# A change to a kernel

A Trainium2 kernel in Tile. Each change is traced through the code before it is run; then its result is given, and at the end why.

## The inputs

From the reference program:

~~~python
D_MODEL = 2048
BATCH = 1
SEQ = 256
DEPTH = 1
MIX_WIDTH = D_MODEL
ATTN_HEAD_DIM = 128
ATTN_WIDTH = MIX_WIDTH // 2
ATTN_HEADS = ATTN_WIDTH // ATTN_HEAD_DIM
MOBA_BLOCK = 256
MOBA_TOPK = 3
MOBA_QCHUNK = 32
REL_BUCKETS = 32
REL_MAX_DIST = 128
SSM_WIDTH = MIX_WIDTH - ATTN_WIDTH
SSM_HEAD_DIM = 64
SSM_HEADS = SSM_WIDTH // SSM_HEAD_DIM
SSM_GROUPS = 2
SSM_HEADS_PER_GROUP = SSM_HEADS // SSM_GROUPS
SSM_STATE = 128
SSM_CONV = 4
SSM_CHUNK = 128
SSM_CONV_CH = SSM_WIDTH + 2 * SSM_GROUPS * SSM_STATE
IN_COLS = 3 * ATTN_WIDTH + SSM_WIDTH + SSM_CONV_CH + SSM_HEADS
FFN_HIDDEN = 256 * (-(-8 * D_MODEL // (3 * 256)))
FFN_CONV = 3
NORM_EPS = 1e-6
NEG = -1e30
kernel_name = 'hybrid_moba_ssd_convffn'
_drawn_inputs = setup_inputs
def setup_inputs(seed: int = 0) -> dict:
    key = jax.random.key(seed)
    ks = jax.random.split(key, 18)
    f32 = jnp.float32
    def normal(k, shape, scale):
        return jax.random.normal(k, shape, f32) * scale
    def gain(k, width):
        return 1.0 + normal(k, (DEPTH, width), 0.02)
    x = normal(ks[0], (BATCH, SEQ, D_MODEL), 1.0)
    rel_bias = normal(ks[1], (REL_BUCKETS, ATTN_HEADS), 0.5)
    ln_mix_pre = gain(ks[2], D_MODEL)
    w_in = normal(ks[3], (DEPTH, D_MODEL, IN_COLS), D_MODEL ** -0.5)
    ssm_conv_w = normal(ks[4], (DEPTH, SSM_CONV, SSM_CONV_CH), SSM_CONV ** -0.5)
    ssm_conv_b = normal(ks[5], (DEPTH, SSM_CONV_CH), 0.02)
    dt0 = jnp.exp(jax.random.uniform(ks[6], (DEPTH, SSM_HEADS), f32, math.log(1e-3), math.log(1e-1)))
    dt_bias = dt0 + jnp.log(-jnp.expm1(-dt0))
    a_log = jnp.log(jax.random.uniform(ks[7], (DEPTH, SSM_HEADS), f32, 1.0, 16.0))
    d_skip = 1.0 + normal(ks[8], (DEPTH, SSM_HEADS), 0.1)
    ssm_norm_w = gain(ks[9], SSM_WIDTH)
    w_out = normal(ks[10], (DEPTH, MIX_WIDTH, D_MODEL), MIX_WIDTH ** -0.5)
    ln_mix_post = gain(ks[11], D_MODEL)
    ln_ffn_pre = gain(ks[12], D_MODEL)
    w_ffn_up = normal(ks[13], (DEPTH, D_MODEL, 2 * FFN_HIDDEN), D_MODEL ** -0.5)
    ffn_conv_w = normal(ks[14], (DEPTH, FFN_CONV, 2 * FFN_HIDDEN), FFN_CONV ** -0.5)
    ffn_conv_b = normal(ks[15], (DEPTH, 2 * FFN_HIDDEN), 0.02)
    w_ffn_down = normal(ks[16], (DEPTH, FFN_HIDDEN, D_MODEL), FFN_HIDDEN ** -0.5)
    ln_ffn_post = gain(ks[17], D_MODEL)
    return {'x': x, 'rel_bias': rel_bias, 'ln_mix_pre': ln_mix_pre, 'w_in': w_in,
            'ssm_conv_w': ssm_conv_w, 'ssm_conv_b': ssm_conv_b, 'dt_bias': dt_bias, 'a_log': a_log,
            'd_skip': d_skip, 'ssm_norm_w': ssm_norm_w, 'w_out': w_out, 'ln_mix_post': ln_mix_post,
            'ln_ffn_pre': ln_ffn_pre, 'w_ffn_up': w_ffn_up, 'ffn_conv_w': ffn_conv_w,
            'ffn_conv_b': ffn_conv_b, 'w_ffn_down': w_ffn_down, 'ln_ffn_post': ln_ffn_post}
def setup_inputs(seed=0):
    import zlib
    import numpy as np
    out = dict(_drawn_inputs(seed))
    spreads = {}
    factors = {'ssm_norm_w': 3.671,
     'ln_mix_post': 3.532,
     'ln_ffn_pre': 3.511,
     'ffn_conv_b': 3.477,
     'ln_ffn_post': 4.892}
    for name, (base, spread) in spreads.items():
        noise = np.random.default_rng([zlib.crc32(name.encode()), seed]).standard_normal(out[name].shape)
        drawn = base * np.exp(spread * noise) if base else spread * noise
        out[name] = jnp.asarray(drawn.astype(out[name].dtype))
    for name, factor in factors.items():
        out[name] = (out[name] * factor).astype(out[name].dtype)
    return out
~~~

## The kernel

This version passes the check below. Lines that stand in the diff are not repeated here, as marked.

~~~python
from contextlib import ExitStack
import numpy as np
import concourse.bass as bass
import concourse.tile as tile
from concourse import mybir
from concourse._compat import with_exitstack
F32 = mybir.dt.float32
F32R = mybir.dt.float32r
I32 = mybir.dt.int32
AF = mybir.ActivationFunctionType
ALU = mybir.AluOpType
AX = mybir.AxisListType
PSUM = bass.MemoryType.PSUM
DRAM = bass.MemoryType.DRAM
P = 128
D = 2048
S = 256
NT = S // P
KT = D // P
H = 8
SH = 16
SG = 2
FF = 5632
NF = FF // P
HALF = NF // 2
EPS = 1e-6
NEG = -1e30
QSCALE = 128.0 ** -0.5
UE = 1024
# ... lines 30 to 55 stand in the diff
        return self.ready.pop(0)
@with_exitstack
def decoder_layer(ctx, tc, x, xT, win, wdt, wout, wup, wdown, relb, vec, cols, mconv, fconv,
                  consts, onehot, out):
    nc = tc.nc
    ctx.enter_context(nc.allow_non_contiguous_dma(reason="overlapping rows of the bias table"))
    pers = ctx.enter_context(tc.tile_pool(name="pers", bufs=1))
    wp = ctx.enter_context(tc.tile_pool(name="wp", bufs=1))
    acc = ctx.enter_context(tc.tile_pool(name="acc", bufs=4, space=PSUM))
    msc = ctx.enter_context(tc.tile_pool(name="msc", bufs=4, space=PSUM))
    aux = nc.gpsimd.dma_start
    def row_bcast(off, n):
        return bass.AP(tensor=vec.tensor, offset=vec.offset + off, ap=[[0, P], [1, n]])
    def psum(name):
        return msc.tile([P, 512], F32, name=name, tag="m")
    def tok(t):
        return slice(t * P, (t + 1) * P)
    def chunk(c):
# ... lines 74 to 90 stand in the diff
        return mean_rsqrt(a, 1.0 / n)
    def along_tokens(dst, rs):
        ps = psum("prb")
        for t in range(NT):
            nc.tensor.transpose(ps[:, tok(t)], rs[t].to_broadcast([P, P]), ident)
        nc.scalar.copy(dst, ps[:, :S])
    def square_sum(dst, src):
        junk = pers.tile([P, 512], F32, name="junk", tag="junk", bufs=1)
        nc.scalar.activation(junk, src, AF.Square, accum_out=dst)
    def split_evac(dst, k, ts, ps):
        hi, lo = dst[0][:, k, ts], dst[1][:, k, ts]
        nc.scalar.copy(hi, ps)
        nc.vector.tensor_tensor(lo, ps, f32(hi), op=ALU.subtract)
    def split_scaled(dst, k, ts, src, w):
        hi, lo = dst[0][:, k, ts], dst[1][:, k, ts]
        nc.scalar.activation(hi, src, AF.Copy, scale=w)
        nc.vector.scalar_tensor_tensor(lo, src, w, f32(hi), op0=ALU.mult, op1=ALU.subtract)
    def cols_part(ps, w, aT, k, j):
        ah, al = aT
        s = tok(j)
        nc.tensor.matmul(ps, w[0][:, s], ah[:, k, :], start=(k == 0), stop=False)
        nc.tensor.matmul(ps, w[0][:, s], al[:, k, :], start=False, stop=False)
        nc.tensor.matmul(ps, w[1][:, s], ah[:, k, :], start=False, stop=(k == KT - 1))
    def cols_tile(ps, aT):
        for u in range(2):
            w = ws.take()
# ... lines 117 to 122 stand in the diff
            for j in range(8):
                for i, ps in enumerate(pss):
                    cols_part(ps, w[i], aT, u * 8 + j, j)
            for _ in pss:
                ws.fetch()
    def col_psum():
        return acc.tile([P, 512], F32, name="pa", tag="a")[:, :S]
    def chunk_psums():
        return [acc.tile([P, 512], F32, name="pa", tag="a") for _ in range(NT)]
    def rows_part(ps, w, aT, k0, t, first, last):
        ah, al = aT
        for j in range(2):
            s = chunk(j)
            a, b = ah[:, k0 + j, tok(t)], al[:, k0 + j, tok(t)]
            nc.tensor.matmul(ps, a, w[0][:, s], start=(first and j == 0), stop=False)
            nc.tensor.matmul(ps, a, w[1][:, s], start=False, stop=False)
            nc.tensor.matmul(ps, b, w[0][:, s], start=False, stop=(last and j == 1))
    def rows_chunk(pss, aT, kts, first=True, last=True, stagger=0, done=None):
        n = len(kts)
        for i in range(n - stagger):
            w = ws.take()
            for t in range(NT):
                rows_part(pss[t], w, aT, kts[i], t, first and i == 0, last and i == n - 1)
# ... lines 146 to 155 stand in the diff
    ws = Weights(nc, wp, [win[i] for i in range(win.shape[0])]
                 + [wout[i] for i in range(wout.shape[0])]
                 + [w for half in range(2)
                    for w in [wup[half * 88 + i] for i in range(88)]
                    + [wdown[half * 44 + i] for i in range(44)]])
# ... lines 161 to 168 stand in the diff
        mx = mctx.enter_context(tc.tile_pool(name="mx", bufs=1))
        mT = [mx.tile([P, KT, S], F32R, name=f"m{c}") for c in "hl"]
        with ExitStack() as actx:
# ... lines 172 to 230 stand in the diff
            nc.scalar.activation(e, e, AF.Exp)
            nc.vector.tensor_scalar(s1, e, 2.0, None, op0=ALU.add)
            nc.vector.reciprocal(s1, s1)
            nc.vector.tensor_tensor(s1, s1, e, op=ALU.mult)
            nc.vector.tensor_tensor(s2, s1, s1, op=ALU.mult)
            nc.vector.tensor_scalar(q1, s2, 2.0 / 17, 2.0 / 15, op0=ALU.mult, op1=ALU.add)
            for c in (13, 11, 9, 7, 5, 3, 1):
                nc.vector.tensor_tensor(q1, q1, s2, op=ALU.mult)
                nc.vector.tensor_scalar(q1, q1, 2.0 / c, None, op0=ALU.add)
            nc.vector.tensor_tensor(q1, q1, s1, op=ALU.mult)
            nc.vector.scalar_tensor_tensor(dts, dxr, 0.0, q1, op0=ALU.max, op1=ALU.add)
            nc.vector.tensor_tensor(adt, dts, aneg[:, None, :].to_broadcast([P, NT, SH]),
                                    op=ALU.mult)
            acs, nacs = small("acs"), small("nacs")
            dec, eacs = (ax.tile([P, SH], F32, name=n) for n in ("dec", "eacs"))
            pc = psum("pc").rearrange("p (t c) -> p t c", t=4)
            for t in range(NT):
                nc.tensor.matmul(pc[:, t, :SH], tri, adt[:, t, :], start=True, stop=True)
            nc.tensor.matmul(pc[:, 2, :SH], ones.to_broadcast([P, P]), adt[:, 0, :], start=True,
                             stop=True)
            nc.vector.tensor_copy(acs, pc[:, :NT, :SH])
            nc.vector.tensor_scalar(nacs, acs, -1.0, None, op0=ALU.mult)
            nc.vector.tensor_tensor(dec, pc[:, 2, :SH], acs[:, 0, :], op=ALU.subtract)
            nc.scalar.activation(dec, dec, AF.Exp)
            nc.scalar.activation(eacs, acs[:, 1, :], AF.Exp)
            pat = psum("pat")
            for t in range(NT):
                nc.tensor.transpose(pat[:SH, tok(t)], acs[:, t, :], ident)
            acr = ax.tile([SH, S], F32, name="acr")
            nc.vector.tensor_copy(acr, pat[:SH, :S])
            acd = dr.tile([SH, S], F32, name="acd")
            aux(out=acd, in_=acr)
            def conv_mix(f, ps, dst):
                wv = mch[:, f, :]
                u, c, th = (ax.tile([P, S], F32, name="cm" + n, tag="cv", bufs=5) for n in "uct")
                nc.vector.tensor_tensor(u, ps, rbc, op=ALU.mult)
                nc.scalar.activation(c, u, AF.Identity, scale=wv[:, 3:4], bias=wv[:, 4:5])
                for sh in (1, 2, 3):
                    nc.vector.scalar_tensor_tensor(c[:, sh:], u[:, :S - sh], wv[:, 3 - sh:4 - sh],
                                                   c[:, sh:], op0=ALU.mult, op1=ALU.add)
# ... lines 271 to 281 stand in the diff
                    cols_tile(pa, hT)
                if f >= 8:
                    conv_mix(f, pa, bc[:, f - 8, :])
                else:
                    xsT = ax.tile([P, S], F32, name="xsT", tag="cv", bufs=5)
                    conv_mix(f, pa, xsT)
                    px = psum("px")
                    for t in range(NT):
                        nc.tensor.transpose(px[:, tok(t)], xsT[:, tok(t)], ident)
                    for t in range(NT):
                        nc.scalar.copy(xs[t][:, tok(f)], px[:, tok(t)])
                if f == 9:
                    pbt = psum("pbt").rearrange("p (g c) -> p g c", c=P)
                    for g in range(SG):
                        nc.tensor.transpose(pbt[:, g, :], bc[:, g, :P], ident)
                    nc.scalar.copy(btok, pbt[:, :SG, :])
                if f == 11:
                    pcb = psum("pcb").rearrange("p (t g c) -> p t g c", t=NT, g=SG)
                    for t in range(NT):
                        for g in range(SG):
                            nc.tensor.matmul(pcb[:, t, g, :], bc[:, g, tok(t)],
                                             bc[:, 2 + g, tok(t)], start=True, stop=True)
                    nc.scalar.copy(cbT, pcb)
            bv = pers.tile([P, 2, D], F32, name="bv", tag="xt", bufs=1)
            bias = bv[:, 0, :].rearrange("p (h c) -> p h c", h=H)
# ... lines 307 to 313 stand in the diff
            for hh in range(2):
                hank = ax.tile([P, 4, S], F32, name="hank", tag="acsb", bufs=2)
                aux(out=hank, in_=bass.AP(tensor=rd.tensor, offset=rd.offset + hh * 4 * RELW,
                                          ap=[[1, P], [RELW, 4], [1, S]]))
                for i in range(2):
                    pb = psum("pb").rearrange("p (h c) -> p h c", h=2)
                    nc.tensor.matmul(pb, flip, hank[:, 2 * i:2 * i + 2, :], start=True, stop=True)
                    h0 = hh * 4 + i * 2
                    nc.scalar.copy(bias[:, h0:h0 + 2, :], pb)
            def per_head(ap, n):
                return ap[:, :, None].to_broadcast([P, n, 64])
            def heads(ap):
                return ap.rearrange("p (h d) -> p h d", d=64)
            prev = ax.tile([P, SG, 512], F32, name="prev")
            def ssd(t, g):
                hs = slice(g * 8, g * 8 + 8)
                xg = xs[t][:, chunk(g)]
                row = ax.tile([P, 8, P], F32, name="row", tag="acsb", bufs=2)
# ... lines 332 to 340 stand in the diff
                    seg = row[:, b * 4:b * 4 + 4, :]
                    for i in range(4):
                        h = g * 8 + b * 4 + i
                        nc.vector.scalar_tensor_tensor(seg[:, i, :], seg[:, i, :],
# ... lines 345 to 351 stand in the diff
                py = psum("py")
                for i in range(8):
                    nc.tensor.matmul(py[:, i * 64:(i + 1) * 64], mts[i // 4][:, i % 4, :],
# ... lines 355 to 361 stand in the diff
                    nc.scalar.copy(prev[:, g, :], pst)
                else:
                    po = psum("po")
                    nc.tensor.matmul(po, bc[:, 2 + g, tok(1)], prev[:, g, :], start=True,
                                     stop=True)
                    yo = ax.tile([P, 512], F32, name="yo", tag="xc", bufs=2)
                    nc.vector.tensor_tensor(heads(yo), heads(po), per_head(eacs[:, hs], 8),
                                            op=ALU.mult)
                    nc.vector.tensor_tensor(xg, xg, yo, op=ALU.add)
            for g in range(SG):
                for t in range(NT):
                    ssd(t, g)
            for c in range(2):
                pss = chunk_psums()
                rows_chunk(pss, hT, range(0, KT, 2))
                for t in range(NT):
                    y = xs[t][:, chunk(c)]
                    sz = ax.tile([P, 512], F32, name="sz", tag="sz", bufs=2)
                    nc.scalar.activation(sz, pss[t], AF.Tanh, scale=rh[:, t:t + 1])
                    nc.vector.scalar_tensor_tensor(sz, sz, 1.0, pss[t], op0=ALU.add, op1=ALU.mult)
                    nc.vector.scalar_tensor_tensor(y, sz, rh[:, t:t + 1], y, op0=ALU.mult,
                                                   op1=ALU.mult)
                    sg = ax.tile([P, 1], F32, name="sg", tag="sg", bufs=2)
                    square_sum(sg, y)
                    rg = mean_rsqrt(sg, 1.0 / 512)
                    nc.vector.tensor_scalar(y, y, rg, None, op0=ALU.mult)
                    pt = psum("pyt").rearrange("p (j c) -> p j c", c=P)
                    for j in range(4):
                        nc.tensor.transpose(pt[:, j, :], y[:, tok(j)], ident)
                    for j in range(4):
                        k = c * 4 + j
                        split_scaled(mT, 8 + k, tok(t), pt[:, j, :], nw[:, k:k + 1])
            for c in range(2):
                pss = chunk_psums()
                rows_chunk(pss, hT, range(0, KT, 2))
                for t in range(NT):
                    nc.scalar.activation(v[:, t, chunk(c)], pss[t], AF.Copy, scale=rr[:, t:t + 1])
            def attention(h, qT, kT):
                lg = psum("lg")
                nc.tensor.matmul(lg[:, :S], qT[:, tok(1)], kT, start=True, stop=True)
                nc.tensor.matmul(lg[:, S:S + P], qT[:, tok(0)], kT[:, tok(0)], start=True,
                                 stop=True)
                pm = ax.tile([P, 3 * P], F32, name="pm", tag="pm", bufs=3)
                parts = (slice(0, S), slice(S, S + P))
                nc.vector.tensor_tensor(pm[:, :S], lg[:, :S], bias[:, h, :], op=ALU.add)
                nc.vector.tensor_tensor(pm[:, S:], lg[:, S:S + P], bias[:, h, P:], op=ALU.add)
                st = ax.tile([P, 4], F32, name="st", tag="st", bufs=2)
                for i, p in enumerate(parts):
                    nc.vector.tensor_reduce(st[:, i:i + 1], pm[:, p], axis=AX.X, op=ALU.max)
                nc.vector.tensor_scalar(st[:, :2], st[:, :2], -1.0, None, op0=ALU.mult)
                for i, p in enumerate(parts):
                    nc.scalar.activation(pm[:, p], pm[:, p], AF.Exp, bias=st[:, i:i + 1],
                                         accum_out=st[:, 2 + i:3 + i])
                nc.vector.reciprocal(st[:, 2:], st[:, 2:])
                for i, p in enumerate(parts):
                    nc.vector.tensor_scalar(pm[:, p], pm[:, p], st[:, 2 + i:3 + i], None,
                                            op0=ALU.mult)
                pt = psum("ppt")
                for j, i in enumerate((2, 0, 1)):
                    nc.tensor.transpose(pt[:, tok(j)], pm[:, tok(i)], ident)
                pT = ax.tile([P, 3 * P], F32, name="pT", tag="pm", bufs=3)
                nc.scalar.copy(pT, pt[:, :3 * P])
                po = psum("pav")
                nc.tensor.matmul(po[:, :S], v[:, 0, tok(h)], pT[:, :S], start=True, stop=False)
                nc.tensor.matmul(po[:, P:S], v[:, 1, tok(h)], pT[:, S:], start=False, stop=True)
                split_evac(mT, h, slice(0, S), po[:, :S])
            for h in range(H):
                pq = col_psum()
                cols_tile(pq, hT)
                qT = ax.tile([P, S], F32, name="qT", tag="qk", bufs=4)
                nc.vector.scalar_tensor_tensor(qT, pq, QSCALE, rbc, op0=ALU.mult, op1=ALU.mult)
                pk = col_psum()
                cols_tile(pk, hT)
                kT = ax.tile([P, S], F32, name="kT", tag="qk", bufs=4)
                nc.vector.tensor_tensor(kT, pk, rbc, op=ALU.mult)
                attention(h, qT, kT)
        mm = pers.tile([P, NT, D], F32, name="mm", tag="mm", bufs=1)
        xt = pers.tile([P, NT, D], F32, name="xt", tag="xt", bufs=1)
        for t in range(NT):
            aux(out=xt[:, t, :], in_=x[0, tok(t), :])
# ... lines 442 to 447 stand in the diff
            def fn(t, ps):
                square_sum(ss[0][t][:, c:c + 1], ps)
                nc.vector.tensor_tensor(mm[:, t, chunk(c)], ps, wpost[:, chunk(c)], op=ALU.mult)
            return fn
        r2 = []
        def last_post(t, ps):
            post(3)(t, ps)
            r = row_sum_rsqrt(ss[0][t], D)
            for q in range(4):
# ... lines 457 to 468 stand in the diff
        lo, hi = range(8, KT, 2), range(0, 8, 2)
        first = [chunk_psums() for _ in range(2)]
        for c in range(2):
            rows_chunk(first[c], mT, lo, last=False)
        for c in range(2):
# ... lines 474 to 480 stand in the diff
    wpo = fp.tile([P, D], F32, name="wpo")
    aux(out=wpo, in_=row_bcast(V_FFNPOST, D))
    gT = [fp.tile([P, HALF, S], F32R, name=f"g{c}", tag=f"g{c}") for c in "hl"]
    fa = pers.tile([P, NT, D], F32, name="fa", tag="mm", bufs=1)
    rb2 = pers.tile([P, S], F32, name="rb2", tag="rbc", bufs=1)
    def conv_ffn(f, ps):
        wv = fcv[:, f, :]
        u, c = (fp.tile([P, S], F32, name="cf" + n, tag="cf", bufs=8) for n in "uc")
        nc.vector.tensor_tensor(u, ps, rb2, op=ALU.mult)
        nc.scalar.activation(c, u, AF.Identity, scale=wv[:, 2:3], bias=wv[:, 3:4])
        for sh in (1, 2):
            nc.vector.scalar_tensor_tensor(c[:, sh:], u[:, :S - sh], wv[:, 2 - sh:3 - sh],
                                           c[:, sh:], op0=ALU.mult, op1=ALU.add)
        return c
    def fdone(half, c):
        def fn(t, ps):
            f = fa[:, t, chunk(c)]
            if half == 0:
                nc.scalar.copy(f, ps)
                return
            nc.vector.tensor_tensor(f, ps, f, op=ALU.add)
            square_sum(ss[2][t][:, c:c + 1], f)
            nc.vector.tensor_tensor(f, f, wpo[:, chunk(c)], op=ALU.mult)
            if c < 3:
                return
            r = row_sum_rsqrt(ss[2][t], D)
            for q in range(4):
                cs = chunk(q)
                x1 = xt[:, t, cs]
                if q == 1:
                    nc.scalar.activation(fa[:, t, cs], fa[:, t, cs], AF.Copy, scale=r)
                    nc.gpsimd.tensor_tensor(x1, x1, fa[:, t, cs], op=ALU.add)
                else:
                    nc.vector.scalar_tensor_tensor(x1, fa[:, t, cs], r, x1, op0=ALU.mult,
                                                   op1=ALU.add)
                (nc.sync if q % 2 else nc.scalar).dma_start(out=out[0, tok(t), cs], in_=x1)
        return fn
    for half in range(2):
        for i in range(HALF):
            f = half * HALF + i
            pg, pu = col_psum(), col_psum()
            if f == 0:
                cols_pair([pg, pu], h2)
                along_tokens(rb2, r2)
            else:
                cols_tile(pg, h2)
            cg = conv_ffn(f, pg)
            nc.scalar.activation(cg, cg, AF.Gelu_apprx_tanh)
            if f > 0:
                cols_tile(pu, h2)
            cu = conv_ffn(NF + f, pu)
# ... lines 532 to 540 stand in the diff
    a = w.reshape(k // 1024, 8, P, n // P, P)
    return np.ascontiguousarray(a.transpose(3, 0, 2, 1, 4)).reshape(-1, P, UE)
def _rows_units(w):
    k, n = w.shape
    a = w.reshape(k // 256, 2, P, n // 512, 512)
    return np.ascontiguousarray(a.transpose(3, 0, 2, 1, 4)).reshape(n // 512, k // 256, P, UE)
def _one_hot():
    n = np.arange(256)
    nf = np.maximum(n, 1).astype(np.float32)
    large = 16 + (np.log(nf / np.float32(16)) / np.float32(np.log(8.0)) * np.float32(16)).astype(np.int32)
    bucket = np.where(n < 16, n, np.minimum(large, 31))
    oh = np.zeros((33, RELW), np.float32)
    for m in range(RELW):
        d = 255 - m
        oh[bucket[d] if d >= 0 else 32, m] = 1.0
    return oh
def _constants():
    i = np.arange(P)
    c = np.zeros((P, 4, P), np.float32)
    c[i, 0, i] = 1.0
    c[i, 1, P - 1 - i] = 1.0
    c[:, 2, :] = i[:, None] <= i[None, :]
    c[:, 3, :] = np.where(i[:, None] <= i[None, :], 0.0, NEG)
    return c
def kernel(**inputs):
    import concourse.bacc as bacc
    from concourse.bass_utils import run_bass_kernel_spmd
    a = {n: np.asarray(v) for n, v in inputs.items()}
    w_in, w_out, w_up, w_down = (a[n][0] for n in ("w_in", "w_out", "w_ffn_up", "w_ffn_down"))
    def cols(w):
        return _cols_units(w)
    def rows(w):
# ... lines 573 to 580 stand in the diff
    ssm, att = [4, 5, 6, 7], [0, 1, 2, 3]
    wout = np.concatenate([o[0, ssm], o[1, ssm], o[0, att], o[1, att],
# ... lines 583 to 589 stand in the diff
        t = np.concatenate([w[0], b], axis=0)
        return np.ascontiguousarray(t.reshape(t.shape[0], -1, P).transpose(2, 1, 0))
    f4 = np.float32
    arrays = {
        "x": a["x"],
        "xT": np.ascontiguousarray(a["x"][0].reshape(S, KT, P).transpose(2, 1, 0)),
        "win": win,
        "wdt": wdt,
        "wout": wout,
        "wup": wup,
# ... lines 600 to 608 stand in the diff
        "onehot": _one_hot(),
    }
    nc = bacc.Bacc("TRN2", target_bir_lowering=False, num_devices=1)
    args, feed = [], {}
    for name, arr in arrays.items():
        arr = np.ascontiguousarray(arr)
        feed[f"in_{name}_dram"] = arr
        args.append(nc.dram_tensor(f"in_{name}_dram", arr.shape, mybir.dt.from_np(arr.dtype),
                                   kind="ExternalInput").ap())
    args.append(nc.dram_tensor("out_0_dram", (1, S, D), F32, kind="ExternalOutput").ap())
    with tile.TileContext(nc) as tc:
        decoder_layer(tc, *args)
    r = run_bass_kernel_spmd(nc, [feed], core_ids=[0])
    return r.results[0]["out_0_dram"]
~~~

## The check

Each version is built for the chip and then run in the instruction-level simulator with its race detector on. The run must end, and the outputs must be finite and agree with the reference within bounds. A version can fail by a data race, a semaphore race, a deadlock, NaN or inf, wrong values, a read of memory that it has not written, or a refusal by the build. The simulator fills memory that was never written with NaN and refuses most reads of bytes that still belong to an earlier tile. Tile gives a tile its slot at its first write; tiles of one tag take their slots in the order in which the code first writes them, while other ready work may be reordered; a deadlock over slots is found when the kernel is built. The race detector takes semaphore waits and drains, with what follows from them, as order. Queue order serves between TensorE's matmuls and transposes, except in the row-tile case below; on another engine it does not order a compute instruction's write after an earlier compute instruction's read, whatever the distance. It also counts as data races, when nothing orders them, two engines on one PSUM bank and 32-partition quadrant, reads included; two matmuls from different row tiles of one tiling mode into one bank and quadrant; and two Pool instructions in which different Q7 cores both read or both write the same 16 partitions, the cores being counted from each operand's start partition. A wait on an engine's compute instruction covers its earlier compute instructions. Most reads of SBUF or PSUM bytes last written under another tensor's name are refused, padding included.

## Change 1, to the kernel above

~~~diff
--- before.py
+++ after.py
@@ -30,26 +30,32 @@
 RELW = 384
 RAWB = 4
 SPLB = 4
-V_MIXPOST, V_FFNPOST, V_HEADS = 0, D, 2 * D
+C3 = 88 + 24
+V_MIXPOST, V_FFNPRE, V_FFNPOST, V_HEADS = 0, D, 2 * D, 3 * D
 def f32(ap):
     return ap.bitcast(F32)
 class Weights:
     def __init__(self, nc, pool, units):
         self.nc, self.pool, self.units = nc, pool, units
-        self.fetched, self.taken, self.ready = 0, 0, []
+        self.fetched, self.ready, self.place = 0, [], {}
     def fetch(self):
-        if self.fetched == len(self.units):
-            return
         nc = self.nc
-        src = self.units[self.fetched]
-        self.fetched += 1
-        raw = self.pool.tile([P, UE], F32, name="raw", tag="raw", bufs=RAWB)
-        nc.sync.dma_start(out=raw, in_=src)
-        hi = self.pool.tile([P, UE], F32R, name="whi", tag="whi", bufs=SPLB)
-        nc.scalar.copy(hi, raw)
-        lo = self.pool.tile([P, UE], F32R, name="wlo", tag="wlo", bufs=SPLB)
-        nc.vector.tensor_tensor(lo, raw, f32(hi), op=ALU.subtract)
-        self.ready.append((hi, lo))
+        while self.fetched < len(self.units):
+            i = self.fetched
+            self.fetched += 1
+            raw = self.pool.tile([P, UE], F32, name="raw", tag="raw", bufs=RAWB)
+            nc.sync.dma_start(out=raw, in_=self.units[i])
+            own = i in self.place
+            if own:
+                hi, lo = self.place[i]
+            else:
+                hi, lo = (self.pool.tile([P, UE], F32R, name="w" + n, tag="w" + n, bufs=SPLB)
+                          for n in ("hi", "lo"))
+            nc.scalar.copy(hi, raw)
+            nc.vector.tensor_tensor(lo, raw, f32(hi), op=ALU.subtract)
+            self.ready.append((hi, lo))
+            if not own:
+                return
     def take(self):
         while not self.ready:
             self.fetch()
@@ -74,17 +80,15 @@
         return slice(c * 512, (c + 1) * 512)
     def mean_rsqrt(src, inv):
         w = src.shape[-1]
-        a, y, q = (pers.tile([P, w], F32, name="rs" + n, tag=f"rs{n}{w}", bufs=4) for n in "ayq")
+        a, y, q, r = (pers.tile([P, w], F32, name="rs" + n, tag=f"rs{n}{w}", bufs=4)
+                      for n in "ayqr")
         nc.vector.tensor_scalar(a, src, inv, EPS, op0=ALU.mult, op1=ALU.add)
-        nc.vector.tensor_scalar(q.bitcast(I32), a.bitcast(I32), 1, None,
-                                op0=ALU.logical_shift_right)
-        nc.vector.tensor_scalar(y.bitcast(I32), q.bitcast(I32), -1.0, float(0x5F3759DF),
-                                op0=ALU.mult, op1=ALU.add)
-        for _ in range(3):
-            nc.vector.scalar_tensor_tensor(q, y, -0.5, y, op0=ALU.mult, op1=ALU.mult)
-            nc.vector.tensor_tensor(q, q, a, op=ALU.mult)
-            nc.vector.scalar_tensor_tensor(y, q, 1.5, y, op0=ALU.add, op1=ALU.mult)
-        return y
+        nc.gpsimd.tensor_tensor(y, a, mhalf[:, :w], op=ALU.pow)
+        nc.vector.tensor_tensor(q, y, y, op=ALU.mult)
+        nc.vector.tensor_tensor(q, q, a, op=ALU.mult)
+        nc.vector.tensor_scalar(q, q, -0.5, 1.5, op0=ALU.mult, op1=ALU.add)
+        nc.vector.tensor_tensor(r, y, q, op=ALU.mult)
+        return r
     def row_sum_rsqrt(parts, n):
         a = pers.tile([P, 1], F32, name="rsum", tag="rsum", bufs=4)
         nc.vector.tensor_reduce(a, parts, axis=AX.X, op=ALU.add)
@@ -117,6 +121,13 @@
             for j in range(8):
                 cols_part(ps, w, aT, u * 8 + j, j)
             ws.fetch()
+    def cols_group(pss, aT):
+        for u in range(2):
+            for ps in pss:
+                w = ws.take()
+                for j in range(8):
+                    cols_part(ps, w, aT, u * 8 + j, j)
+                ws.fetch()
     def cols_pair(pss, aT):
         for u in range(2):
             w = [ws.take() for _ in pss]
@@ -146,10 +157,14 @@
             ws.fetch()
         tail = [ws.take() for _ in range(stagger)]
         for t in range(NT):
-            for j, w in enumerate(tail):
+            half = stagger // 2
+            order = list(range(stagger)) if t == 0 else (list(range(half, stagger))
+                                                         + list(range(half)))
+            for o, j in enumerate(order):
                 i = n - stagger + j
-                rows_part(pss[t], w, aT, kts[i], t, first and i == 0, last and i == n - 1)
-                if t == NT - 1:
+                rows_part(pss[t], tail[j], aT, kts[i], t, first and n == stagger and o == 0,
+                          last and o == stagger - 1)
+                if t == NT - 1 and j >= half:
                     ws.fetch()
             if done:
                 done(t, pss[t])
@@ -161,8 +176,12 @@
     cst = pers.tile([P, 4, P], F32, name="cst")
     ident, flip, tri, negm = (cst[:, i, :] for i in range(4))
     ones = tri[:, P - 1:P]
-    cw = pers.tile([P, 40], F32, name="cw")
-    lnm, lnf, nw = cw[:, :KT], cw[:, KT:2 * KT], cw[:, 2 * KT:]
+    cw = pers.tile([P, 24], F32, name="cw")
+    lnm, nw = cw[:, :KT], cw[:, KT:]
+    mhalf = pers.tile([P, 2], F32, name="mhalf")
+    nc.vector.memset(mhalf, -0.5)
+    warm = pers.tile([P, 2], F32, name="warm")
+    nc.scalar.activation(warm, mhalf, AF.Exp)
     rbc = pers.tile([P, S], F32, name="rbc", tag="rbc", bufs=1)
     hT = [pers.tile([P, KT, S], F32R, name=f"h{c}", tag="h", bufs=2) for c in "hl"]
     with ExitStack() as mctx:
@@ -172,59 +191,74 @@
             ax = actx.enter_context(tc.tile_pool(name="ax", bufs=1))
             dr = actx.enter_context(tc.tile_pool(name="dr", bufs=1, space=DRAM))
             xr = pers.tile([P, KT, S], F32, name="xr", tag="mm", bufs=1)
-            aux(out=cw, in_=cols)
-            for g, n in ((0, 4), (4, 4), (8, 8)):
+            nc.sync.dma_start(out=cw, in_=cols)
+            def load_x(g, n):
                 nc.sync.dma_start(out=xr[:, g:g + n, :], in_=xT[:, g:g + n, :])
+                for k in range(g, g + n):
+                    split_scaled(hT, k, slice(0, S), xr[:, k, :], lnm[:, k:k + 1])
+            load_x(0, 4)
+            ws.fetch()
+            load_x(4, 4)
+            for _ in range(3):
                 ws.fetch()
-            aux(out=cst, in_=consts)
+            load_x(8, 8)
             hv = ax.tile([P, 3, SH], F32, name="hv")
-            aux(out=hv, in_=row_bcast(V_HEADS, 48))
+            nc.sync.dma_start(out=hv, in_=row_bcast(V_HEADS, 48))
             wdr = ax.tile([P, KT, SH], F32, name="wdr")
-            aux(out=wdr, in_=wdt)
+            nc.sync.dma_start(out=wdr, in_=wdt)
             mch = ax.tile([P, 12, 5], F32, name="mch")
-            aux(out=mch, in_=mconv)
+            nc.sync.dma_start(out=mch, in_=mconv)
+            nc.sync.dma_start(out=cst, in_=consts)
             rb = ax.tile([33, H], F32, name="rb")
             aux(out=rb, in_=relb)
-            oh = ax.tile([33, RELW], F32, name="oh", tag="t4", bufs=2)
+            oh = ax.tile([33, RELW], F32, name="oh", tag="t4", bufs=1)
             aux(out=oh, in_=onehot)
-            for k in range(KT):
-                split_scaled(hT, k, slice(0, S), xr[:, k, :], lnm[:, k:k + 1])
-            for _ in range(SPLB - 3):
-                ws.fetch()
-            pab = [col_psum() for _ in range(2)]
-            cols_pair(pab, hT)
-            pms = [psum("pms") for _ in range(NT)]
+            xs = [ax.tile([P, 1024], F32, name=f"xs{t}") for t in range(NT)]
+            xsq = [xs[i].rearrange("p (k c) -> p k c", c=S) for i in range(2)]
+            pab = [psum("pab")[:, :S] for _ in range(2)] + [col_psum() for _ in range(2)]
+            cols_group(pab, hT)
+            sq = [ax.tile([P, 4, S], F32, name="sq", tag="acsb", bufs=2) for _ in range(2)]
+            for g in range(4):
+                xg = xr[:, g * 4:g * 4 + 4, :]
+                if g < 2:
+                    nc.gpsimd.tensor_tensor(sq[g], xg, xg, op=ALU.mult)
+                else:
+                    nc.gpsimd.tensor_tensor(xsq[g - 2], xg, xg, op=ALU.mult)
+                if g > 0:
+                    s_g = sq[1] if g == 1 else xsq[g - 2]
+                    nc.vector.tensor_tensor(sq[0], sq[0], s_g, op=ALU.add)
+            nc.vector.tensor_tensor(sq[0][:, :2], sq[0][:, :2], sq[0][:, 2:], op=ALU.add)
+            nc.vector.tensor_tensor(sq[0][:, 0], sq[0][:, 0], sq[0][:, 1], op=ALU.add)
             ms = ax.tile([P, NT], F32, name="ms")
-            for g in range(4):
-                sq = ax.tile([P, 4, S], F32, name="sq", tag="acsb", bufs=2)
-                nc.gpsimd.tensor_tensor(sq, xr[:, g * 4:g * 4 + 4, :], xr[:, g * 4:g * 4 + 4, :],
-                                        op=ALU.mult)
-                for j in range(4):
-                    for t in range(NT):
-                        nc.tensor.matmul(pms[t][:, :1], sq[:, j, tok(t)], ones,
-                                         start=(g + j == 0), stop=(g + j == 6))
             for t in range(NT):
-                nc.vector.tensor_copy(ms[:, t:t + 1], pms[t][:, :1])
+                pms = psum("pms")
+                nc.tensor.matmul(pms[:, :1], sq[0][:, 0, tok(t)], ones, start=True, stop=True)
+                nc.vector.tensor_copy(ms[:, t:t + 1], pms[:, :1])
             rr = mean_rsqrt(ms, 1.0 / D)
             along_tokens(rbc, [rr[:, t:t + 1] for t in range(NT)])
+            wd = ax.tile([P, KT, 2, SH], F32R, name="wd")
+            nc.scalar.copy(wd[:, :, 0, :], wdr)
+            nc.vector.tensor_tensor(wd[:, :, 1, :], wdr, f32(wd[:, :, 0, :]), op=ALU.subtract)
             rh = ax.tile([P, NT], F32, name="rh")
             nc.vector.tensor_scalar(rh, rr, 0.5, None, op0=ALU.mult)
             nc.vector.tensor_scalar(mch, mch, 0.5, None, op0=ALU.mult)
-            nc.vector.tensor_tensor(wdr, wdr, lnm[:, :, None].to_broadcast([P, KT, SH]),
-                                    op=ALU.mult)
             aneg = ax.tile([P, SH], F32, name="aneg")
             nc.scalar.activation(aneg, hv[:, 1, :], AF.Exp)
             nc.vector.tensor_scalar(aneg, aneg, -1.0, None, op0=ALU.mult)
             def small(name):
                 return ax.tile([P, NT, SH], F32, name=name)
-            pd = psum("pd").rearrange("p (t c) -> p t c", t=NT)
+            pd = [psum("pd").rearrange("p (i c) -> p i c", c=SH) for _ in range(NT)]
             dxr = small("dxr")
             for t in range(NT):
                 for k in range(KT):
-                    nc.tensor.matmul(pd[:, t, :SH], xr[:, k, tok(t)], wdr[:, k, :],
-                                     start=(k == 0), stop=(k == KT - 1))
+                    nc.tensor.matmul(pd[t][:, :2, :], hT[0][:, k, tok(t)], wd[:, k],
+                                     start=(k == 0), stop=False)
+                    nc.tensor.matmul(pd[t][:, 0, :], hT[1][:, k, tok(t)], wd[:, k, 0, :],
+                                     start=False, stop=(k == KT - 1))
             for t in range(NT):
-                nc.vector.scalar_tensor_tensor(dxr[:, t, :], pd[:, t, :SH], rr[:, t:t + 1],
+                nc.scalar.activation(dxr[:, t, :], pd[t][:, 1, :], AF.Copy)
+                nc.vector.tensor_tensor(dxr[:, t, :], dxr[:, t, :], pd[t][:, 0, :], op=ALU.add)
+                nc.vector.scalar_tensor_tensor(dxr[:, t, :], dxr[:, t, :], rr[:, t:t + 1],
                                                hv[:, 0, :], op0=ALU.mult, op1=ALU.add)
             e, s1, s2, q1, dts, adt = (small(n) for n in ("de", "ds", "dss", "dq", "dts", "adt"))
             nc.vector.scalar_tensor_tensor(e, dxr, -1.0, dxr, op0=ALU.mult, op1=ALU.min)
@@ -271,11 +305,10 @@
                 nc.scalar.activation(th, c, AF.Tanh)
                 nc.vector.scalar_tensor_tensor(dst, th, 1.0, c, op0=ALU.add, op1=ALU.mult)
             bc = ax.tile([P, 4, S], F32, name="bc")
-            xs = [ax.tile([P, 1024], F32, name=f"xs{t}") for t in range(NT)]
             btok = ax.tile([P, SG, P], F32, name="btok")
             cbT = ax.tile([P, NT, SG, P], F32, name="cbT")
             for f in (8, 9, 10, 11, 0, 1, 2, 3, 4, 5, 6, 7):
-                if f in (8, 9):
+                if f >= 8:
                     pa = pab[f - 8]
                 else:
                     pa = col_psum()
@@ -307,7 +340,7 @@
             v = bv[:, 1, :].rearrange("p (t c) -> p t c", t=NT)
             pr = psum("pr")
             nc.tensor.matmul(pr[:H, :RELW], rb, oh, start=True, stop=True)
-            rv = ax.tile([H, RELW], F32, name="rv", tag="t4", bufs=2)
+            rv = ax.tile([H, RELW], F32, name="rv", tag="t4", bufs=1)
             nc.vector.tensor_copy(rv, pr[:H, :RELW])
             rd = dr.tile([H, RELW], F32, name="rd")
             aux(out=rd, in_=rv)
@@ -332,9 +365,9 @@
                 aux(out=row, in_=bass.AP(tensor=acd.tensor, offset=acd.offset + g * 8 * S + t * P,
                                          ap=[[0, P], [S, 8], [1, P]]))
                 xc = ax.tile([P, 512], F32, name="xc", tag="xc", bufs=2)
-                nc.vector.tensor_tensor(heads(xc), heads(xg), per_head(dts[:, t, hs], 8),
+                nc.gpsimd.tensor_tensor(heads(xc), heads(xg), per_head(dts[:, t, hs], 8),
                                         op=ALU.mult)
-                nc.vector.tensor_tensor(heads(xg), heads(xg), per_head(hv[:, 2, hs], 8),
+                nc.gpsimd.tensor_tensor(heads(xg), heads(xg), per_head(hv[:, 2, hs], 8),
                                         op=ALU.mult)
                 mts = []
                 for b in range(2):
@@ -345,7 +378,7 @@
                                                        nacs[:, t, h:h + 1], negm,
                                                        op0=ALU.add, op1=ALU.add)
                     nc.scalar.activation(seg, seg, AF.Exp)
-                    nc.vector.tensor_tensor(seg, seg,
+                    nc.gpsimd.tensor_tensor(seg, seg,
                                             cbT[:, t, g, :][:, None, :].to_broadcast([P, 4, P]),
                                             op=ALU.mult)
                     mts.append(seg)
@@ -355,7 +388,7 @@
                                      xc[:, i * 64:(i + 1) * 64], start=True, stop=True)
                 nc.vector.tensor_tensor(xg, xg, py, op=ALU.add)
                 if t == 0:
-                    nc.vector.tensor_tensor(heads(xc), heads(xc), per_head(dec[:, hs], 8),
+                    nc.gpsimd.tensor_tensor(heads(xc), heads(xc), per_head(dec[:, hs], 8),
                                             op=ALU.mult)
                     pst = psum("pst")
                     nc.tensor.matmul(pst, btok[:, g, :], xc, start=True, stop=True)
@@ -442,6 +475,10 @@
         px = mctx.enter_context(tc.tile_pool(name="px", bufs=1))
         wpost = px.tile([P, D], F32, name="wpost")
         aux(out=wpost, in_=row_bcast(V_MIXPOST, D))
+        lnrow = px.tile([P, D], F32, name="lnrow")
+        aux(out=lnrow, in_=row_bcast(V_FFNPRE, D))
+        own = [px.tile([P, 4, UE], F32R, name=f"own{c}") for c in "hl"]
+        ws.place.update({C3 + i: (own[0][:, i, :], own[1][:, i, :]) for i in range(4)})
         ss = [[pers.tile([P, 4], F32, name=f"ss{n}{t}") for t in range(NT)] for n in range(3)]
         h2 = [pers.tile([P, KT, S], F32R, name=f"h2{c}", tag="h", bufs=2) for c in "hl"]
         def post(c):
@@ -457,12 +494,12 @@
                 x1 = xt[:, t, chunk(q)]
                 nc.vector.scalar_tensor_tensor(x1, mm[:, t, chunk(q)], r, x1, op0=ALU.mult,
                                                op1=ALU.add)
+                hl = px.tile([P, 512], F32, name="hl", tag="hl", bufs=2)
+                nc.gpsimd.tensor_tensor(hl, x1, lnrow[:, chunk(q)], op=ALU.mult)
                 pt = psum("pxt").rearrange("p (j c) -> p j c", c=P)
                 for j in range(4):
-                    nc.tensor.transpose(pt[:, j, :], x1[:, tok(j)], ident)
-                for j in range(4):
-                    k = q * 4 + j
-                    split_scaled(h2, k, tok(t), pt[:, j, :], lnf[:, k:k + 1])
+                    nc.tensor.transpose(pt[:, j, :], hl[:, tok(j)], ident)
+                split_evac(h2, slice(q * 4, q * 4 + 4), tok(t), pt)
             for q in range(4):
                 square_sum(ss[1][t][:, q:q + 1], xt[:, t, chunk(q)])
             r2.append(row_sum_rsqrt(ss[1][t], D))
@@ -474,7 +511,7 @@
             rows_chunk(first[c], mT, hi, first=False, done=post(c))
         both = list(lo) + list(hi)
         rows_chunk(chunk_psums(), mT, both, done=post(2))
-        rows_chunk(chunk_psums(), mT, both, stagger=SPLB, done=last_post)
+        rows_chunk(chunk_psums(), mT, both, stagger=8, done=last_post)
     fp = ctx.enter_context(tc.tile_pool(name="fp", bufs=1))
     fcv = fp.tile([P, 2 * NF, 4], F32, name="fcv")
     aux(out=fcv, in_=fconv)
@@ -532,9 +569,13 @@
             nc.vector.tensor_tensor(cu, cg, cu, op=ALU.mult)
             nc.scalar.copy(gT[0][:, i, :], cu)
             nc.vector.tensor_tensor(gT[1][:, i, :], cu, f32(gT[0][:, i, :]), op=ALU.subtract)
+        if half == 1:
+            own = [pers.tile([P, 4, UE], F32R, name=f"end{c}", tag="h", bufs=2) for c in "hl"]
+            n = len(ws.units) - 8
+            ws.place.update({n + i: (own[0][:, i, :], own[1][:, i, :]) for i in range(4)})
         for c in range(4):
             last = half == 1 and c == 3
-            rows_chunk(chunk_psums(), gT, range(0, HALF, 2), stagger=(SPLB if last else 0),
+            rows_chunk(chunk_psums(), gT, range(0, HALF, 2), stagger=(8 if last else 0),
                        done=fdone(half, c))
 def _cols_units(w):
     k, n = w.shape
@@ -573,8 +614,7 @@
         return _rows_units(w).reshape(-1, P, UE)
     xbc = cols(w_in[:, 4096:5632])
     q, k = (cols(w_in[:, o:o + 1024]).reshape(H, 2, P, UE) for o in (0, 1024))
-    pair = [0, 2, 1, 3]
-    win = np.concatenate([xbc[16:20][pair], xbc[20:], xbc[:16], rows(w_in[:, 3072:4096]), rows(w_in[:, 2048:3072]),
+    win = np.concatenate([xbc[16:24:2], xbc[17:24:2], xbc[:16], rows(w_in[:, 3072:4096]), rows(w_in[:, 2048:3072]),
                           np.stack([q, k], axis=1).reshape(-1, P, UE)])
     wdt = np.ascontiguousarray(w_in[:, 5632:].reshape(KT, P, SH).transpose(1, 0, 2))
     o = _rows_units(w_out)
@@ -583,7 +623,7 @@
                            o[2, ssm + att], o[3, ssm + att]])
     up = cols(w_up).reshape(2, NF, 2, P, UE)
     wup = np.ascontiguousarray(up.transpose(1, 0, 2, 3, 4)).reshape(-1, P, UE)
-    wup[:4] = wup[:4][pair]
+    wup[:4] = wup[[0, 2, 1, 3]]
     d = _rows_units(w_down).reshape(4, 2, HALF // 2, P, UE)
     wdown = np.ascontiguousarray(d.transpose(1, 0, 2, 3, 4)).reshape(-1, P, UE)
     def taps(w, b):
@@ -600,9 +640,9 @@
         "wdown": wdown,
         "relb": np.concatenate([a["rel_bias"], np.full((1, H), NEG, f4)]),
         "vec": np.concatenate([a[n].reshape(-1) for n in
-                               ("ln_mix_post", "ln_ffn_post", "dt_bias", "a_log", "d_skip")]),
+                               ("ln_mix_post", "ln_ffn_pre", "ln_ffn_post", "dt_bias", "a_log", "d_skip")]),
         "cols": np.concatenate([a[n].reshape(-1, P).T for n in
-                                ("ln_mix_pre", "ln_ffn_pre", "ssm_norm_w")], axis=1),
+                                ("ln_mix_pre", "ssm_norm_w")], axis=1),
         "mconv": taps(a["ssm_conv_w"], a["ssm_conv_b"]),
         "fconv": taps(a["ffn_conv_w"], a["ffn_conv_b"]),
         "consts": _constants(),
~~~

### Trace

1. Hunks in order.
 - Constants: `C3 = 112`, new `V_FFNPRE`, shifted `V_*`.
 - `Weights.fetch`: a loop; units in `place` use given tiles instead of tags `whi`/`wlo`.
 - `mean_rsqrt`: Pool `pow`, one Newton step, new tag `rsr{w}`.
 - `cols_group`: new. `rows_chunk`: the tail order differs for t=1, and fetches occur only for j >= half.
 - `cw` [P,24]; new `mhalf`, `warm`.
 - Prologue: loads move to sync, `split_scaled` follows each load, `t4` drops to one slot, `xs` moves earlier and holds squares, four `pab` (two from "m", two from "a"), new `wd`, two `pd` banks.
 - Convolution: `f >= 8` uses `pab`. Four `ssd` products move to Pool.
 - `px`: `lnrow`, `own`, `hl`; `last_post` evacuates with `split_evac`. Both staggers become 8; `end` tiles use tag "h".
 - Host: `win` order, `wup`, `vec`, `cols`.

2. Weight counts. `win` holds 24 + 16 + 16 + 32 = 88 units and `wout` 4 x 8 = 32, so chunk 3 starts at 88 + 24 = 112, which equals `C3`. The prologue does 1 + 3 = 4 fetches, so four pool units stay ahead. `ws.place.update` runs with 88 taken and 92 fetched, well before 112. After unit 108 is taken, one fetch brings 112..115 into `own` and 116 into the pool; units 109, 110, 111 bring 117, 118, 119. The eight takes of the tail then find exactly 112..119. Only four pool slots are held, so no slot deadlock forms.

3. Tail order, chunk 3: n = 8, stagger = 8, so the first loop has no trips. For t=0 the order is 0..7; for t=1 it is 4,5,6,7,0,1,2,3. Start comes at o=0 in both and stop at o=7. `tail[j]` pairs with `kts[j]`, so weight and activation match. Fetches follow j=4..7 at t=1, after the last read of 116..119; they bring 120..123 and restore the lead of four. With stagger 0, `half = 0`, the orders are empty and `done` still runs.

4. Last down chunk: total units are 88 + 32 + 2 x 132 = 384, so n = 376. Chunk 3 of half 1 covers 373..383. The first loop takes 373..375 with start at i=0. Taking 372 brings 376..379 into `end` and 380; then 381..383 follow. The tail has `n == stagger` false, so start is not repeated. Middle trip: j=4 uses kts[7], unit 380. Does `end` overwrite live `h2`? Both are 16 KiB under tag "h". The last `h2` reads are the `cols_tile` matmuls before the down loop, and none depends on unit 376 or later. The first write of `end` can wait for them. Closed.

5. Prologue data. `cw` gets 16 + 8 = 24 columns from the host, matching `lnm` and `nw`; `lnf` has no remaining reader. `load_x` covers k 0..3, 4..7 and 8..15. `xbc[16:24:2]` is the first half of tiles 8..11 and `xbc[17:24:2]` the second, as `cols_group` takes them: u=0 for four banks, then u=1. Each group has its own bank, so the interleaved start flags do not clear one another. After 8 units `xbc[:16]` serves f=0..7.

6. Does tag "m" deadlock? `pab[0]` and `pab[1]` hold two of four slots until `conv_mix`, which needs `rbc`, which needs `prb`. First writes run pab, pab, pms, pms, prb. Slots are drawn from a free pool, and both `pms` are released by `tensor_copy` into `ms`, which needs no `rbc`. `prb` takes one of those. `pd`, `pd`, `pc` and `pat` likewise recycle two slots: `pd` frees after `dxr`, and `prb` after its copy. A strict rotation would have put `prb` on `pab[0]`, but allocation from free slots does not. In "a", `pab[2:]` leaves two slots and both are freed at f=10, 11 before f=0.

7. Squares. g=0 writes `sq[0]`; g=1 writes `sq[1]` and adds it; g=2 uses `xsq[0]`, g=3 `xsq[1]`. Then four rows fold to two and two to one. The matmul with `ones` (column 127 of `tri`, all 1, loaded through `consts`) gives the token sums. `xs` is later rewritten by `nc.scalar.copy(xs[t][:, tok(f)], ...)` for f=0..7, which covers all 1024 columns under the same tile. The vector reads of the squares are tracked accesses of that tile, so the overwrite waits.

8. `mean_rsqrt`: y = a^(-0.5), q = 1.5 - 0.5·a·y², r = y·q is a correct refinement. `mhalf` is memset over both columns, and w is 1 or 2. All operands are in SBUF, as Pool needs. Whether Pool accepts `pow` the Trainium skill does not say; nothing printed refuses it, so it stays a residual risk. Does `r2[0]` survive four `rsr1` slots? Two later calls precede `along_tokens(rb2, r2)`, so it does.

9. `wd` and `pd`. The factor `lnm` is already in `hT`, so dropping it from `wdr` is right. The first matmul writes columns 0..31 (h·hi, h·lo) and the second adds l·hi on 0..15. Start occurs once per bank at k=0. Columns 16..31 are written by no matmul with stop; "PSUM — Partial Sum Buffer" in the Trainium skill says that flag has no observable effect on hardware. ScalarE reads `pd[t][:, 1, :]` and VectorE then reads `pd[t][:, 0, :]` in the same bank; the vector instruction also reads `dxr[:, t, :]`, written by that activation, so the two do not collide. Both matmul operands are F32R, written by engines under that type.

10. Pool products in `ssd`: `xc`, `xg`, `seg`, `cbT`, `dts`, `dec` and `hv` are all SBUF. `py`, `po` and `pst` stay with VectorE or ScalarE. The in-place `xg` product after the `xc` read is a tracked write after read. The Trainium skill's GPSIMD Engine Reference gives core k partitions 16k..16k+15; every operand starts at 0 and spans 128, so cores do not cross.

11. `last_post`: `hl` = x1·ln_ffn_pre by column, matching the old scale after transposition. `pt` is fully written by four transposes. `split_evac` copies [P,4,128] into `h2[:, 4q:4q+4, tok(t)]`; the subtraction reads `hi`, so the bank accesses are ordered. The `vec` offsets 0, D, 2D, 3D match the host concatenation. `wup[[0, 2, 1, 3]]` equals the old pairing.

12. `t4` with one slot: `rv` is written after the matmul that is the last reader of `oh`, and that matmul does not need `rv`. Closed.

13. Space, with small tiles padded to 32 bytes.
 - `pers`: 2048 + 1024 + 32768 + 16384 + 16384 + 2048 + 1504 = 72160.
 - `wp` 49152 and `mx` 32768 give 154080.
 - `ax`: 2048 (`wd`) + 8192 (`xs`) + 8192 (`acsb`) + 5120 (`cv`) + 4608 (`pm`) + 6 x 4096 (`bc`, `prev`, `xc`, `sz`, `qk` give five, and `btok`, `cbT`, `acr` make the sixth) + 1536 (`t4`) + 1024 (`wdr`) + 2016 of small tiles = 57312. Total 211392, under about 212,800 by about 1,400.
 - `px`: 8192 + 8192 + 32768 + 4096 = 53248. Total 207328, which fits. The later `fp` phase is smaller, without `mx` and `px`.

14. Weighing: no step found a fault. The riskiest new accesses are the two long-held "m" banks, closed by `nc.vector.tensor_copy(ms[:, t:t + 1], pms[:, :1])` freeing slots without `rbc`, and the placed units, closed by the count 112..119. Remaining doubt lies in Pool `pow` and the margin of about 1,400 bytes, both build refusals. The forecast is a pass.

Verdict before the run: it passes the check (chance of passing: 82 in 100).

### Result

The version passed the check.

## Why change 1 passed

A near version read memory that it had not written, or went out of bounds:

~~~text
RuntimeError: Attempt to read data for psum tensor pa_3813 (id: 102) accessed memory that's potentially conflicting with
  - pa_3343 (line 142, id: 98)
~~~

From that version to this one (the hunks that bear on the fault; 2 others are left out):

~~~diff
--- before.py
+++ after.py
@@ -163,5 +163,5 @@
             for o, j in enumerate(order):
                 i = n - stagger + j
-                rows_part(pss[t], tail[j], aT, kts[i], t, first and i == 0,
+                rows_part(pss[t], tail[j], aT, kts[i], t, first and n == stagger and o == 0,
                           last and o == stagger - 1)
                 if t == NT - 1 and j >= half:
~~~

The easiest place to break was the start flag in `rows_chunk`'s tail. In the call with `stagger=8`, `both` holds 8 entries, so the first loop has no trips. For t=1 the order is 4,5,6,7,0,1,2,3. `first and n == stagger and o == 0` puts start on the first matmul issued.

The near version had `first and i == 0`. There t=1 opened with j=4, i=4 and start=False on a fresh `pa`, and start came only at o=4. The opening matmul therefore accumulated onto bytes of the bank's earlier tenant, and the simulator refused: `pa_3813` conflicts with `pa_3343`. That this is the t=1 tile of that chunk is likely; the message gives no loop index. The two other differing hunks are not printed here; they are left out as not bearing on the fault.

The rule is in the Trainium skill, "PSUM — Partial Sum Buffer": a matmul without the first flag adds where the bit is set, and a later first flag clears the bits, so the next write overwrites. By that rule a chip (not run) would lose the sums of units 4 to 7 without an error. The final down chunk was safe either way: n = 11, its tail starts at i=3, and the first loop gives start.

The trace in hindsight. Step 3 decided it: "Start comes at o=0 in both and stop at o=7", checked against the rotated order, and step 4 did the same for n = 11. The counts hold on recomputing: 112, 384, 376, unit 380 and 211392 bytes. Step 6 rested on how slots are taken from the free pool, and step 8 left `pow` on Pool open; the pass settles both for the build and simulator, and the space margin too. Chip behaviour of `pow` is not run.

To carry over. When a change rotates the order of an accumulation chain for one output tile, check that the start flag follows the first matmul issued rather than index 0, for every tile and also when the preceding loop is empty.
